# Two-layer transformer trunk with MLA and forgetting attention, dense and MoE FFNs

A Trainium2 kernel in Tile, and a series of changes to it. Each change is traced through the code, then its result is given.

`Stream` loads weight units into 8 raw slots (13 from `experts` on) of 2,048 floats per partition, splits each non-`ada` piece into F32R halves `hi` and `lo`, and hands the pieces to `ws.get` in one fixed order; `ada` pieces are folded into `mod` or the gate rows. `mm3` forms each product from three matmuls on those halves. `mixer` projects the low-rank, forget-gate, query, key and value columns, scores 16 heads and applies the output weights. Layer 0 continues with `dense`, layer 1 with `experts` at capacity 128 and an overflow path. Tile derives all semaphores from the order of the code, and generators held in `aside` place small steps between projections.

## The inputs

The reference program's inputs, by name, type and shape:

~~~text
x: float32 [1, 256, 1024]
c: float32 [1, 1024]
positions: int32 [1, 256]
ada_w: float32 [2, 1024, 6144]
ada_b: float32 [2, 6144]
attn_norm_g: float32 [2, 1024]
w_in: float32 [2, 1024, 1960]
q_norm_g: float32 [2, 256]
w_uq: float32 [2, 256, 768]
kv_norm_g: float32 [2, 128]
w_ukv: float32 [2, 128, 1024]
fox_forget_b: float32 [2, 8]
mla_out_g: float32 [2, 512]
fox_out_g: float32 [2, 512]
w_o: float32 [2, 1024, 1024]
ffn_norm_g: float32 [2, 1024]
dense_w_gate: float32 [1, 1024, 3584]
dense_w_up: float32 [1, 1024, 3584]
dense_w_down: float32 [1, 3584, 1024]
router_w: float32 [1, 1024, 8]
moe_w_gate: float32 [1, 8, 1024, 3584]
moe_w_up: float32 [1, 8, 1024, 3584]
moe_w_down: float32 [1, 8, 3584, 1024]
final_norm_g: float32 [1024]
~~~

## The kernel

This version passes the check below. Parts that the changes do not touch are left out, as marked.

~~~python
import math
from collections import deque
from contextlib import ExitStack
from functools import partial
import numpy as np
import concourse.bass as bass
import concourse.tile as tile
from concourse import mybir
from concourse.bass import ds
from concourse._compat import with_exitstack
F32 = mybir.dt.float32
F32R = mybir.dt.float32r
BF16 = mybir.dt.bfloat16
I32 = mybir.dt.int32
U32 = mybir.dt.uint32
AF = mybir.ActivationFunctionType
ALU = mybir.AluOpType
AX = mybir.AxisListType
P = 128
D = 1024
KD = D // P
S = 256
NB = S // P
H = 8
HD = 64
ROPE = 32
FF = 3584
NF = FF // P
E = 8
CH = 4
FC = FF // CH
NFC = FC // P
DEPTH = 2
EPS = 1e-6
MLA_SCALE = 96.0 ** -0.5
FOX_SCALE = 0.125
NEG = -1.0e30
CAP = P
V_ADAB, V_ATTN, V_FFN, V_QN, V_KVN, V_OUT, V_FB = 0, 48, 56, 64, 66, 67, 75
V_LAYER = 76
C_ID, C_FREQ, C_PHASE, C_SIGN, C_TRI, C_ONES, C_MASK, C_IOTA = 0, 128, 129, 130, 132, 260, 388, 644
C_ALL = 772
RAW = 2048
RAW_BUFS = 8
SPLIT = 1024
GATES = (2, 5)
FIRST = (0, 0)
HELD = ((1, 5),)
SPLIT_BUFS = 4
MORE_BUFS = 5
LAST = 3
AHEAD = (1, 2)
TWO_PI = 2.0 * math.pi
ROUND = 12582912.0
PI_IN = 3.1415925
def _two_pi_parts():
    a = np.float32(6.28125)
    b = np.float32(np.floor((TWO_PI - float(a)) * 2.0 ** 21) / 2.0 ** 21)
    c = np.float32(TWO_PI - float(a) - float(b))
    return float(a), float(b), float(c)
class Stream:
# ... lines 62 to 73 left out
    def extend(self, raws, splits):
        for i in range(MORE_BUFS):
            self.pool_of[self.loaded + i] = raws
        self.bufs += MORE_BUFS
        self.turns.append(splits)
        self.load()
    def load(self, most=None):
# ... lines 81 to 83 left out
        while self.loaded < min(self.oldest + (most or self.bufs), len(self.sources)):
# ... lines 85 to 87 left out
            t = pool.tile([P, RAW], F32, tag="raw", name=f"raw{self.loaded}")
# ... lines 89 to 91 left out
    def prep(self, lazy=False):
# ... lines 93 to 104 left out
        else:
            self.turns.append(self.turns.pop(0))
            pool, *tags, bufs = self.turns[-1]
            hi, lo = (pool.tile([P, SPLIT], F32R, tag=tag, name=f"w{i}", bufs=bufs) for tag in tags)
# ... lines 109 to 113 left out
            self.prepped += 1
    def rest(self, n=None):
        n = len(self.ready) if n is None else n
        while len(self.ready) - len(self.halves) < n:
            u, raw, hi, lo = self.halves.pop(0)
            self.nc.vector.tensor_sub(lo, raw, hi.bitcast(F32))
            self.used(u)
    def used(self, u):
        self.left[u] -= 1
        self.load()
    def pump(self, most=None, need=0, lazy=False):
        n = 0
        while self.next_prep < len(self.pieces) and (most is None or n < most):
            if self.pieces[self.next_prep][3] is None:
                ahead = len(self.turns) - (self.prepped >= self.given + need)
                if self.prepped >= self.released + ahead:
                    break
            self.prep(lazy)
            n += 1
    def idle(self, most):
        self.released = self.given
        self.pump(most)
        self.settle()
    def settle(self, every=False):
        left = []
        for item in self.late:
            if every or item[1] <= 0:
                for put in item[0]() or ():
                    put()
            else:
                item[1] -= 1
                left.append(item)
        self.late = left
    def get(self, n=1):
        self.settle()
        self.released = self.given
        self.pump(need=n)
        self.rest(n)
        self.given += n
        got, self.ready = self.ready[:n], self.ready[n:]
        assert len(got) == n
        return got if n > 1 else got[0]
@with_exitstack
def trunk_kernel(ctx: ExitStack, tc: tile.TileContext, x, c, positions, w_early, w_moe, router_w,
                 vecs, ada_b, final_g, consts, out):
    nc = tc.nc
    keep = ctx.enter_context(tc.tile_pool(name="keep", bufs=1))
    raw_pool = ctx.enter_context(tc.tile_pool(name="raws", bufs=RAW_BUFS))
    split_pool = ctx.enter_context(tc.tile_pool(name="splits", bufs=SPLIT_BUFS))
    tiny = ctx.enter_context(tc.tile_pool(name="tiny", bufs=2))
    row_pool = ctx.enter_context(tc.tile_pool(name="rowp", bufs=1))
    acc_pool = ctx.enter_context(tc.tile_pool(name="accs", bufs=1))
    gate_end = ctx.enter_context(ExitStack())
    gate_pool = gate_end.enter_context(tc.tile_pool(name="gate", bufs=1))
    psum = ctx.enter_context(tc.tile_pool(name="psum", bufs=1, space=bass.MemoryType.PSUM))
    ctx.enter_context(tc.manual_schedule())
    def scratch(shape, dtype, name):
        return tiny.tile(shape, dtype, tag="w2", name=name, bufs=4)
    def bank(tag, shape, name):
        return psum.tile(shape, F32, tag=tag, name=name, bufs={"A": 4, "B": 2, "C": 2}[tag])
    c_sb = keep.tile([P, KD], F32, name="c_sb")
    c_line = acc_pool.tile([1, D], F32, tag="acc", name="c_line")
    cn = keep.tile([P, C_ALL], F32, name="cn")
    vc = keep.tile([P, DEPTH * V_LAYER], F32, name="vc")
    x_sb = keep.tile([P, NB, D], F32, name="x_sb")
    rw = keep.tile([P, KD * E + P - E], F32, name="rw")
    pos_i = keep.tile([P, S], I32, name="pos_i")
    mod = [keep.tile([P, 48], F32, name=f"mod{l}") for l in range(DEPTH)]
    rope_t = keep.tile([P, S], F32, name="rope_t")
    eps = keep.tile([P, 1], F32, name="eps")
    one = keep.tile([P, 1], F32, name="one")
# ... lines 185 to 197 left out
    def vec(l, at, n):
        return vc[:, l * V_LAYER + at:l * V_LAYER + at + n]
    rows = {}
    def row(src, name, pool, at=0, n=D):
        t = pool.tile([P, n], F32, name=name)
        nc.gpsimd.dma_start(t, bass.AP(tensor=src.tensor, offset=src.offset + at, ap=[[0, P], [1, n]]))
        return t
    c_act = keep.tile([P, KD], F32, name="c_act")
# ... lines 206 to 209 left out
    def fold(w, l, section, k):
# ... lines 211 to 222 left out
        if k == 0:
            accs[l, section] = acc_pool.tile([P, D], F32, name="acc")
# ... lines 225 to 230 left out
        def done():
            def add(hf, ps):
                g = rows[l, section][:, hf * 512:hf * 512 + 512]
                nc.vector.tensor_add(g, g, ps)
            adds = []
            for hf in range(2):
                ps = bank(fold_bank[0], [P, 512], "ps_fold")
                nc.tensor.matmul(ps, ones, accs[l, section][:, hf * 512:hf * 512 + 512], start=True, stop=True)
                adds.append(partial(add, hf, ps))
            return adds
        return done
    sources, pieces = [], []
    def unit(src, parts):
        n = sum(size_of(y) for y in parts)
        sources.append((bass.AP(tensor=src[0].tensor, offset=src[0].offset + src[1], ap=[[n, P], [1, n]]), n))
        o = 0
        for y in parts:
            place[y] = (len(sources) - 1, o)
            o += size_of(y)
        return P * n
    place = {}
    order = early_order()
    at = 0
    for parts in early_units():
# ... lines 255 to 262 left out
    for y in moe_order():
        if y in at:
            unit(at[y][:2], at[y][2])
        order.append(y)
    for y in order:
        pieces.append((*place[y], size_of(y), y[1:] if y[0] == "ada" else None))
    ws = Stream(nc, sources, pieces, raw_pool, split_pool, fold)
    def mm3(out_, lh, ll, rh, rl, start, stop):
        nc.tensor.matmul(out_, lh, rh, start=start, stop=False)
        nc.tensor.matmul(out_, lh, rl, start=False, stop=False)
        nc.tensor.matmul(out_, ll, rh, start=False, stop=stop)
    def square_sum(src, dst):
        j = scratch([P, 512], BF16, "junk")
        nc.scalar.activation(j, src, AF.Square, accum_out=dst)
    def row_r(ss, n, name, between=None):
        r = tiny.tile([P, 1], F32, name="r_" + name, bufs=4)
        part = eps
        for i in range(ss.shape[1] - 1):
            m = tiny.tile([P, 1], F32, name="rs_m", bufs=4)
            nc.vector.scalar_tensor_tensor(m, ss[:, i:i + 1], 1.0 / n, part, ALU.mult, ALU.add)
            part = m
        if between:
            between()
        nc.scalar.activation(r, ss[:, -1:], AF.Ln, scale=1.0 / n, bias=part)
        nc.scalar.activation(r, r, AF.Exp, scale=-0.5)
        return r
    def row_diag(ss, n, name, between=None):
        r = row_r(ss, n, name, between)
        dg = tiny.tile([P, P], F32, name="diag", bufs=4)
        nc.vector.tensor_scalar(dg, ident, r, None, ALU.mult)
        return r, dg
    def turned(src, b, dg, ps):
        for kk in range(len(ps)):
            for j in range(2):
                k = 2 * kk + j
                nc.tensor.matmul(ps[kk][:, j, b * P:(b + 1) * P], src[:, b, k * P:(k + 1) * P], dg,
                                 start=True, stop=True)
    def turned_x():
        ps = [bank(tag, [P, 2, S], "ps_nt") for tag in "CCBB"]
        for b in range(NB):
            ss = tiny.tile([P, 2], F32, name="ss", bufs=4)
            for hf in range(2):
                square_sum(x_sb[:, b, hf * 512:hf * 512 + 512], ss[:, hf:hf + 1])
            turned(x_sb, b, row_diag(ss, D, "x")[1], ps)
        return ps
    def scale_of(l, at_g, section, pool, name):
        a = pool.tile([P, KD], F32, name=name)
        nc.vector.scalar_tensor_tensor(a, mod[l][:, section * 8:section * 8 + 8], 1.0,
                                       vec(l, at_g, KD), ALU.add, ALU.mult)
        return a
    def split(hi, lo, src):
        nc.scalar.activation(hi, src, AF.Copy)
        nc.vector.tensor_sub(lo, src, hi.bitcast(F32))
    def modulated_T(l, at_g, sc, sh, ps, hi, lo):
        ws.rest()
        n = len(ps)
        a = scale_of(l, at_g, sc, tiny, "a_col")
        def made(kk):
            hf = scratch([P, 2, S], F32, "hf")
            for j in range(2):
                k = 2 * kk + j
                shift = mod[l][:, sh * KD + k:sh * KD + k + 1]
                if kk % 2:
                    nc.scalar.activation(hf[:, j], ps[kk][:, j], AF.Identity, scale=a[:, k:k + 1], bias=shift)
                else:
                    nc.vector.tensor_scalar(hf[:, j], ps[kk][:, j], a[:, k:k + 1], shift, ALU.mult, ALU.add)
            return hf
# ... lines 330 to 332 left out
                hf.append(made(kk + 2))
            split(hi[:, 2 * kk:2 * kk + 2], lo[:, 2 * kk:2 * kk + 2], hf[kk])
    def first_modulated_T(ps, hi, lo, steps):
        a = tiny.tile([P, KD], F32, name="a_col")
        k, rest = 0, None
        for n, bring in steps:
            bring()
            if rest:
                rest()
            c = slice(k, k + n)
            nc.vector.scalar_tensor_tensor(a[:, c], mod[0][:, KD + k:KD + k + n], 1.0, vec(0, V_ATTN + k, n),
                                           ALU.add, ALU.mult)
            hf = scratch([P, n, S], F32, "hf")
            for j in range(n):
                nc.scalar.activation(hf[:, j], ps[(k + j) // 2][:, (k + j) % 2], AF.Identity,
                                     scale=a[:, k + j:k + j + 1], bias=mod[0][:, k + j:k + j + 1])
            nc.scalar.activation(hi[:, c], hf, AF.Copy)
            rest = partial(nc.vector.tensor_sub, lo[:, c], hf, hi[:, c].bitcast(F32))
            k += n
        rest()
    def close(l, section, acc, parts, n, table=None):
        ps = [bank(tag, [P, 2, S], "ps_nt") for tag in "BBCC"]
        ss = [tiny.tile([P, 2], F32, name="ss", bufs=4) for _ in range(NB)]
        rs = []
        for b in range(NB):
            for hf in range(2):
# ... lines 359 to 364 left out
                square_sum(x_sb[:, b, c], ss[b][:, hf:hf + 1])
            rs.append(row_diag(ss[b], D, "x", ws.rest if b else None))
        if table:
            nc.scalar.preload_act_table_set(table)
# ... lines 369 to 371 left out
    def rope_table():
# ... lines 373 to 375 left out
        nc.vector.tensor_copy(ang[h], pos_i[h])
        nc.vector.tensor_scalar(ang[h], ang[h], cn[h, C_FREQ:C_FREQ + 1], None, ALU.mult)
        nc.vector.tensor_scalar(kf[h], ang[h], 1.0 / TWO_PI, ROUND, ALU.mult, ALU.add)
        nc.vector.tensor_scalar(kf[h], kf[h], -ROUND, None, ALU.add)
        for part in _two_pi_parts():
            nc.vector.scalar_tensor_tensor(ang[h], kf[h], -part, ang[h], ALU.mult, ALU.add)
        nc.vector.tensor_scalar(ang[h], ang[h], cn[h, C_PHASE:C_PHASE + 1], None, ALU.add)
        nc.vector.tensor_scalar(kf[h], ang[h], math.pi, -TWO_PI, ALU.is_gt, ALU.mult)
        nc.vector.tensor_add(ang[h], ang[h], kf[h])
        nc.vector.tensor_scalar(ang[h], ang[h], -PI_IN, PI_IN, ALU.max, ALU.min)
        nc.scalar.activation(rope_t[h], ang[h], AF.Sin, scale=cn[h, C_SIGN:C_SIGN + 1])
    def column_products(hT_hi, hT_lo, ps):
        hi, lo = (x.rearrange("p (k m) -> p k m", k=KD) for x in ws.get())
        for k in range(KD):
            mm3(ps, hi[:, k], lo[:, k], hT_hi[:, k], hT_lo[:, k], k == 0, k == KD - 1)
    def mixer(l, pool, ps_x, loads=None, steps=None):
        hT_hi = pool.tile([P, KD, S], F32R, tag="hi8", name="hT_hi")
        hT_lo = pool.tile([P, KD, S], F32R, tag="lo8", name="hT_lo")
        if steps:
            first_modulated_T(ps_x, hT_hi, hT_lo, steps)
        else:
            modulated_T(l, V_ATTN, 1, 0, ps_x, hT_hi, hT_lo)
        def project(ps):
            column_products(hT_hi, hT_lo, ps)
            after()
        aside = []
        def after():
            ws.idle(2)
            for steps in aside:
                next(steps, None)
        ps_q = bank("A", [P, 2, S], "ps_q")
        ps_k = bank("A", [P, S], "ps_k")
        ps_g = bank("C", [P, S], "ps_g")
        low = [ps_q[:, 0], ps_k, ps_q[:, 1]]
        sq = pool.tile([P, 3, S], F32, tag="sq", name="sq", bufs=1)
        fq = pool.tile([P, H, S], F32, tag="q", name="fq")
        fk = pool.tile([P, H, S], F32, tag="k", name="fk")
        nc.gpsimd.memset(fq[64:96], 1.0)
        nc.gpsimd.memset(fk[64:96], 0.0)
        rot = pool.tile([P, S], F32, name="rot")
        cq_hi = pool.tile([P, 3, S], F32R, name="cq_hi")
        cq_lo = pool.tile([P, 3, S], F32R, name="cq_lo")
        def forget():
            def head_rows(name):
                return pool.tile([P, 3 * P], F32, tag="pr", name=name, bufs=3)[0:8, 0:S]
            z, az = head_rows("fz"), head_rows("faz")
            nc.vector.tensor_scalar(z, ps_g[0:8], vec(l, V_FB, 1)[0:8], None, ALU.add)
            nc.vector.scalar_tensor_tensor(az, z, -1.0, z, ALU.mult, ALU.max)
            nc.vector.tensor_mul(rot[64:P], ps_g[64:P], rope_t[64:P])
            yield
            nc.scalar.activation(az, az, AF.Exp, scale=-1.0)
            nc.scalar.activation(az, az, AF.Ln, bias=one[0:8])
            nc.vector.tensor_add(rot[64:96], rot[64:96], rot[96:P])
            yield
            nc.vector.scalar_tensor_tensor(z, z, 0.0, az, ALU.min, ALU.subtract)
            cum = head_rows("fcum")
            nc.vector.tensor_tensor_scan(cum, ones[0:8, 0:1].to_broadcast([8, S]), z, 0.0, ALU.mult, ALU.add)
            yield
            fp, fn = head_rows("fp"), head_rows("fn")
            nc.vector.tensor_scalar(fp, cum, 1.0 / FOX_SCALE, None, ALU.mult)
            nc.vector.tensor_scalar(fn, cum, -1.0 / FOX_SCALE, None, ALU.mult)
            nc.gpsimd.dma_start(fq[65:66], fp)
            nc.gpsimd.dma_start(fk[64:65], fn)
            nc.gpsimd.dma_start(fk[65:66], cn[0:16, C_ONES:C_ONES + P])
        def norm_low_rank():
            yield
            ps_m = bank("B", [P, 2, S], "ps_m")
            for m in range(2):
                nc.tensor.matmul(ps_m[:, 0], ones, sq[:, m], start=(m == 0), stop=(m == 1))
            nc.tensor.matmul(ps_m[:, 1], ones, sq[:, 2], start=True, stop=True)
            yield
            r = pool.tile([P, 2, S], F32, name="r_lr")
            for m, n in enumerate((256, 128)):
                nc.scalar.activation(r[:, m], ps_m[:, m], AF.Ln, scale=1.0 / n, bias=eps)
            nc.scalar.activation(r, r, AF.Exp, scale=-0.5)
            yield
            cf = pool.tile([P, 3, S], F32, tag="sq", name="cf", bufs=1)
            for m in range(3):
                nc.vector.scalar_tensor_tensor(cf[:, m], low[m],
                                               vec(l, V_QN + m, 1), r[:, m // 2], ALU.mult, ALU.mult)
            yield
            split(cq_hi, cq_lo, cf)
        if steps:
            both = [(ps, *(x.rearrange("p (k m) -> p k m", k=KD) for x in w)) for ps, w in zip((ps_g, low[0]), ws.get(2))]
            for ks in (range(KD - 1), range(KD - 1, KD)):
                for ps, hi, lo in both:
                    for k in ks:
                        mm3(ps, hi[:, k], lo[:, k], hT_hi[:, k], hT_lo[:, k], k == 0, k == KD - 1)
            after()
            nc.sync.dma_start(cn[:, C_TRI:], consts[:, C_TRI:])
        else:
            project(ps_g)
        aside.append(forget())
        for m in range(3):
            if m or not steps:
                project(low[m])
            else:
                after()
            nc.scalar.activation(sq[:, m], low[m], AF.Square)
        aside.append(norm_low_rank())
        for dst in (fq, fk):
            for g in range(2):
                ps = bank("A", [P, 2, S], "ps_f")
                for m in range(2):
                    project(ps[:, m])
                nc.vector.tensor_copy(dst[0:64, 4 * g:4 * g + 4:2], ps[0:64])
                nc.scalar.activation(dst[0:64, 4 * g + 1:4 * g + 4:2], ps[64:P], AF.Copy)
        q, k = None, None
        sums = pool.tile([P, 2, NB, H], F32, name="sums")
        heads = [(1, h) for h in range(H)] + [(0, h) for h in range(H)]
        prob, probT, o_ps = {}, {}, {}
        def score(g, h):
            qt, kt, n, sc = (fq, fk, 96, FOX_SCALE) if g else (q, k, 96, MLA_SCALE)
            ps = bank("A", [P, 3 * P], "ps_s")
            nc.tensor.matmul(ps[:, 0:P], qt[:n, h, 0:P], kt[:n, h, 0:P], start=True, stop=True)
            nc.tensor.matmul(ps[:, P:], qt[:n, h, P:S], kt[:n, h], start=True, stop=True)
            sm = pool.tile([P, 3 * P], F32, name="sm", bufs=2)
            mx = tiny.tile([P, NB], F32, name="mx", bufs=3)
            pr = pool.tile([P, 3 * P], F32, tag="pr", name="pr", bufs=3)
# ... lines 495 to 501 left out
        v = [pool.tile([P, NB, 512], F32, name=f"v{g}") for g in range(2)]
        ps_v = [bank("A", [P, 512], "ps_v") for _ in range(NB)]
        for kk in range(4):
            hi, lo = ws.get()
            for j in range(2):
                kd = 2 * kk + j
                for b in range(NB):
                    t = slice(b * P, (b + 1) * P)
                    mm3(ps_v[b], hT_hi[:, kd, t], hT_lo[:, kd, t], hi[:, j * 512:(j + 1) * 512],
                        lo[:, j * 512:(j + 1) * 512], kd == 0, kd == KD - 1)
            after()
            if kk in AHEAD:
                score(*heads[AHEAD.index(kk)])
# ... lines 515 to 518 left out
        def latent():
            nonlocal q, k
            ws.rest()
            q = pool.tile([P, H, S], F32, tag="q", name="q")
            k = pool.tile([P, H, S], F32, tag="k", name="k")
            nc.vector.tensor_copy(k[64:96], rot[64:96, None, :].to_broadcast([32, H, S]))
            for g in range(2):
                hi, lo = ws.get()
                hi = hi.rearrange("p (h k m) -> p h k m", h=4, k=2)
                lo = lo.rearrange("p (h k m) -> p h k m", h=4, k=2)
                for i in range(2):
                    ps = bank("A", [P, 2, S], "ps_uq")
                    h0 = 4 * g + 2 * i
                    for j in range(2):
                        for m in range(2):
                            mm3(ps[:, j], hi[:, 2 * i + j, m], lo[:, 2 * i + j, m], cq_hi[:, m],
                                cq_lo[:, m], m == 0, m == 1)
                    nc.scalar.activation(q[0:64, h0:h0 + 2], ps[0:64], AF.Copy)
# ... lines 537 to 539 left out
                    nc.vector.tensor_add(q[64:96, h0:h0 + 2], rq[64:96], rq[96:P])
            hi, lo = ws.get()
            hi = hi.rearrange("p (h m) -> p h m", h=H)
            lo = lo.rearrange("p (h m) -> p h m", h=H)
            for i in range(4):
                ps = bank("A", [P, 2, S], "ps_uk")
                for j in range(2):
                    mm3(ps[:, j], hi[:, 2 * i + j], lo[:, 2 * i + j], cq_hi[:, 2], cq_lo[:, 2], True, True)
                if i % 2:
                    nc.vector.tensor_copy(k[0:64, 2 * i:2 * i + 2], ps[0:64])
                else:
                    nc.scalar.activation(k[0:64, 2 * i:2 * i + 2], ps[0:64], AF.Copy)
            for b in range(NB):
                ps = bank("A", [P, 512], "ps_uv")
                t = slice(b * P, (b + 1) * P)
                mm3(ps.rearrange("p (h d) -> p h d", h=H), cq_hi[:, 2, t], cq_lo[:, 2, t],
                    hi[:, :, 64:P], lo[:, :, 64:P], True, True)
                nc.scalar.activation(v[0][:, b], ps, AF.Copy)
        onT_hi = pool.tile([P, KD, S], F32R, tag="hi8", name="onT_hi")
        onT_lo = pool.tile([P, KD, S], F32R, tag="lo8", name="onT_lo")
        def turn(g, h):
            pr = prob.pop((g, h))
            ps = bank("B", [P, 3 * P], "ps_t")
            for i in range(3):
                nc.tensor.transpose(ps[:, i * P:(i + 1) * P], pr[:, i * P:(i + 1) * P], ident)
            pt = pool.tile([P, 3 * P], F32, name="pt", bufs=2)
            nc.scalar.activation(pt, ps, AF.Copy)
            probT[g, h] = pt
        def weigh(g, h):
            if h == 0:
                o_ps[g] = [bank("C", [P, 512], "ps_o") for _ in range(NB)]
            pt = probT.pop((g, h))
            d = slice(h * HD, min(h + 2, H) * HD)
            nc.tensor.matmul(o_ps[g][0][:, d], pt[:, 0:P], v[g][:, 0, d], start=True, stop=True)
            nc.tensor.matmul(o_ps[g][1][:, d], pt[:, P:2 * P], v[g][:, 0, d], start=True, stop=False)
            nc.tensor.matmul(o_ps[g][1][:, d], pt[:, 2 * P:], v[g][:, 1, d], start=False, stop=True)
        o_sb, o_dg = {}, {}
        def group_sums(g):
            rec = pool.tile([P, NB, H], F32, name="rec", bufs=2)
            nc.vector.reciprocal(rec, sums[:, g])
            o_sb[g] = pool.tile([P, NB, 512], F32, name="o_sb")
# ... lines 581 to 585 left out
            for b in range(NB):
                ss = tiny.tile([P, 1], F32, name="ss_o", bufs=4)
                square_sum(o_sb[g][:, b], ss)
                o_dg[g].append(row_diag(ss, 512, "o")[1])
        def group_T(g, between=None):
# ... lines 591 to 593 left out
            def high(kk, j):
                i = 4 * g + 2 * kk + j
                nc.scalar.activation(onT_hi[:, i], ps[kk][:, j], AF.Copy, scale=vec(l, V_OUT + i, 1))
            def low(kk, j):
                i = 4 * g + 2 * kk + j
                nc.vector.scalar_tensor_tensor(onT_lo[:, i], ps[kk][:, j], vec(l, V_OUT + i, 1),
                                               onT_hi[:, i].bitcast(F32), ALU.mult, ALU.subtract)
# ... lines 601 to 608 left out
        def out_part(kd, w, b, hf, start, stop):
            hi, lo = w
            t = slice(b * P, (b + 1) * P)
            c = slice(hf * 512, hf * 512 + 512)
            mm3(acc[b][hf], onT_hi[:, kd, t], onT_lo[:, kd, t], hi[:, c], lo[:, c], start, stop)
        def out_first(kd):
            if not acc:
                acc.extend([bank("A", [P, 512], "ps_w") for _ in range(2)] for _ in range(NB))
            w = ws.get()
            for b in range(NB):
                for hf in range(2):
                    out_part(kd, w, b, hf, kd == 4, False)
# ... lines 621 to 648 left out
    def dense(l, pool, ps_x):
        hT_hi = pool.tile([P, KD, S], F32R, name="dT_hi")
        hT_lo = pool.tile([P, KD, S], F32R, name="dT_lo")
# ... lines 652 to 655 left out
        def down(j, w, b, hf):
            t = slice(b * P, (b + 1) * P)
            c = slice(hf * 512, hf * 512 + 512)
            mm3(acc[b][hf], gs[j][0][:, t], gs[j][1][:, t], w[0][:, c], w[1][:, c], j == 0, j == NF - 1)
        for j in range(NF):
# ... lines 661 to 670 left out
            s = pool.tile([P, S], F32, name="silu", bufs=2)
            nc.scalar.activation(s, ps[:, 0], AF.Silu)
            nc.vector.tensor_mul(s, s, ps[:, 1])
            g_hi = pool.tile([P, S], F32R, name="dg_hi", bufs=LAST + 1)
            g_lo = pool.tile([P, S], F32R, name="dg_lo", bufs=LAST + 1)
# ... lines 676 to 683 left out
    def experts(l, outer, ps_x, rs):
        a = scale_of(l, V_FFN, 4, outer, "a_moe")
        xn = [outer.tile([P, NB, D], BF16, name=f"xn{i}") for i in range(3)]
        ident16 = outer.tile([P, P], BF16, name="ident16")
        tri16 = outer.tile([P, P], BF16, name="tri16")
        ones16 = outer.tile([P, P], BF16, name="ones16")
        for dst, src in ((ident16, ident), (tri16, tri), (ones16, ones)):
            nc.gpsimd.tensor_copy(dst, src)
        posm = outer.tile([P, NB, E], F32, name="posm")
        gates = outer.tile([P, NB, E], F32, name="gates")
        most = outer.tile([P, 1], I32, name="most")
        def shift_col(k):
            return mod[l][:, 24 + k:25 + k]
        back, xe = {}, {}
        def pick(e):
            pk = outer.tile([P, NB, CAP], BF16, name="pick")
# ... lines 700 to 706 left out
            bt = outer.tile([P, S], F32R if e + 1 < E else F32, tag="back", name="back", bufs=2)
# ... lines 708 to 710 left out
        with tc.tile_pool(name="route", bufs=1, reuse_waits="tile") as pool:
            hT = pool.tile([P, KD, S], F32, name="rT")
            rest = [pool.tile([P, D], F32, name="rest", bufs=2) for _ in range(NB)]
# ... lines 714 to 733 left out
            lg = pool.tile([P, NB, E], F32, name="lg")
            top = pool.tile([P, NB, E], F32, name="top")
            ix = pool.tile([P, NB, E], U32, name="ix")
            ixf = pool.tile([P, NB, 2], F32, name="ixf")
            w = outer.tile([P, 4, NB], F32, name="w")
            oh = outer.tile([P, 2, NB, E], F32, name="oh")
            sel = pool.tile([P, NB, E], BF16, name="sel")
# ... lines 741 to 764 left out
            def gating():
                nc.vector.tensor_scalar(w[:, 2], w[:, 1], 1.0, None, ALU.add)
                nc.vector.reciprocal(w[:, 2], w[:, 2])
                nc.vector.tensor_mul(w[:, 3], w[:, 1], w[:, 2])
                of = outer.tile([P, 2, NB, E], F32, name="of")
                for j in range(2):
                    nc.vector.tensor_tensor(of[:, j], oh[:, j],
                                            w[:, 2 + j, :, None].to_broadcast([P, NB, E]), ALU.mult)
                nc.vector.tensor_add(gates, of[:, 0], of[:, 1])
# ... lines 774 to 780 left out
        with tc.tile_pool(name="moe", bufs=1, reuse_waits="tile") as pool:
            def gather(e, pk):
                for k0 in range(0, KD, 2):
                    hi = pool.tile([P, 2, CAP], F32R, name=f"xe_hi{k0}")
                    lo = pool.tile([P, 2, CAP], F32R, name=f"xe_lo{k0}")
# ... lines 786 to 801 left out
            def wide(e, ps):
                for k in range(KD):
                    xe_hi, xe_lo = xe[e][k]
                    hi, lo = ws.get()
                    n = FC // 2
                    for lh, w in ((xe_hi, hi), (xe_hi, lo), (xe_lo, hi)):
                        for hf in range(2):
                            nc.tensor.matmul(ps[hf][:, :n], lh, w[:, hf * n:(hf + 1) * n],
                                             start=(k == 0 and lh is xe_hi and w is hi),
                                             stop=(k == KD - 1 and lh is xe_lo))
                    yield k
            y_ps, jobs = {}, deque()
            def step():
                job = jobs.popleft() if jobs else None
                if job is not None:
                    job()
            def turn(pend):
# ... lines 819 to 821 left out
                if (e, ch) == (E - 1, CH - 1):
                    groups = [(f, min(f + 2, NFC), [pool.tile([P, 2, CAP], F32R, name=f"xe_{w}{f}")
                                                    for w in ("hi", "lo")]) for f in range(0, NFC, 2)]
                else:
                    whole = [pool.tile([P, NFC, CAP], F32R, name=f"g_{w}") for w in ("hi", "lo")]
# ... lines 827 to 852 left out
            def finish(e):
                bt = back.pop(e)
                y = {}
                def gated(hf):
                    y[hf] = [scratch([P, 512], F32, "yt")]
                    nc.vector.tensor_mul(y[hf][0], y_ps[e][hf], rows[l, 5][:, hf * 512:hf * 512 + 512])
                def high(hf):
                    y[hf].append(scratch([P, 512], F32R, "y_hi"))
                    nc.scalar.activation(y[hf][1], y[hf][0], AF.Copy)
                def low(hf):
                    y[hf].append(scratch([P, 512], F32R, "y_lo"))
                    nc.vector.tensor_sub(y[hf][2], y[hf][0], y[hf][1].bitcast(F32))
                def scatter(b, hf):
                    ps = bank("B", [P, 512], "ps_sc")
                    t = slice(b * P, (b + 1) * P)
                    nc.tensor.matmul(ps, bt[:, t], y[hf][1], start=True, stop=False)
                    nc.tensor.matmul(ps, bt[:, t], y[hf][2], start=False, stop=True)
                    xs = x_sb[:, b, hf * 512:hf * 512 + 512]
                    nc.vector.scalar_tensor_tensor(xs, ps, gates[:, b, e:e + 1], xs, ALU.mult, ALU.add)
# ... lines 872 to 876 left out
            def last_rows(e, fg):
# ... lines 878 to 884 left out
                for b in range(NB):
                    ss = tiny.tile([P, 2], F32, name="ss", bufs=4)
# ... lines 887 to 904 left out
            for e in range(E):
                for ch in range(CH):
# ... lines 907 to 915 left out
                    act = pool.tile([P, FC], F32, name="act")
# ... lines 917 to 925 left out
                    for k in wide(e, pu):
                        if k % 2:
                            next(ahead, None)
                        else:
                            step()
                    halves = deque((act[:, hf * n:(hf + 1) * n], pu[hf][:, :n]) for hf in range(2))
                    def product():
                        if halves:
                            h, up = halves.popleft()
                            nc.vector.tensor_mul(h, h, up)
                    new, turned_ = (e, ch, act), iter(())
                    if (e, ch) == (E - 1, CH - 1):
# ... lines 938 to 940 left out
                        product()
                    for f in down(pend) if pend is not None else ():
                        if f >= 2:
                            next(turned_, None)
# ... lines 945 to 957 left out
            fg = raw_pool.tile([P, RAW], F32, tag="raw", name="fg")[:, :D]
            nc.sync.dma_start(fg, bass.AP(tensor=final_g.tensor, offset=final_g.offset, ap=[[0, P], [1, D]]))
            for _ in down(pend):
                pass
            return last_rows(E - 1, fg)
    def overflow(l, hT, posm, gating, gates, most, late):
        n = nc.values_load(most[0:1, 0:1], min_val=0, max_val=S)
        with tc.If(n > CAP):
# ... lines 966 to 969 left out
            def rows_of(e, o, n_):
                return wall[ds(e, 1), o:o + P * n_].rearrange("a (p n) -> p (a n)", p=P)
            with tc.For_i(0, E, 1) as e:
                acc = [[bank("A", [P, 512], "ps_oa") for _ in range(2)] for _ in range(NB)]
                for ch in range(CH):
# ... lines 975 to 982 left out
                    for f in range(NFC):
                        c = slice(f * P, (f + 1) * P)
                        ps = bank("B", [P, 2, S], "ps_og")
                        for i, g in enumerate("gu"):
                            w = acc_pool.tile([P, KD, P], F32, tag=("c_row", "acc")[i], name=f"o{g}")
                            for k in range(KD):
                                nc.sync.dma_start(w[:, k], src[g, k][:, c])
                            for k in range(KD):
                                nc.tensor.matmul(ps[:, i], w[:, k], hT[:, k], start=(k == 0),
# ... lines 992 to 995 left out
                        w = acc_pool.tile([P, D], F32, tag="c_row", name="od")
                        nc.sync.dma_start(w, src["d", f])
                        for hf in range(2):
                            for b in range(NB):
# ... lines 1000 to 1011 left out
    def gate_row(l, section):
        pool = gate_pool if section == 2 else row_pool
        rows[l, section] = pool.tile([P, D], F32, tag=f"gate{section}", name=f"gate{section}_{l}")
        nc.sync.dma_start(rows[l, section],
                          bass.AP(tensor=ada_b.tensor, offset=ada_b.offset + l * 6 * D + section * D,
                                  ap=[[0, P], [1, D]]))
    nc.sync.dma_start(vc, vecs)
    ws.load(1)
    nc.sync.dma_start(x_sb, x.rearrange("(b p) d -> p b d", p=P))
    ws.load()
    c_row = acc_pool.tile([P, D], F32, name="c_row")
    c_wide = row_pool.tile([P, KD, P], F32, tag="gate5", name="c_wide")
    every = tiny.tile([1, P], F32, tag="diag", name="every", bufs=4)
    nc.gpsimd.memset(every, 1.0)
    nc.gpsimd.memset(c_wide, 0.0)
    nc.vector.tensor_copy(c_wide[:, :, 0:1], c_act.rearrange("p (k o) -> p k o", o=1))
    for hf in range(2):
        ps = bank("A", [P, 512], "ps_c")
        c = slice(hf * 512, hf * 512 + 512)
        nc.tensor.matmul(ps, every, c_line[:, c], start=True, stop=True)
        nc.scalar.activation(c_row[:, c], ps, AF.Copy)
    rope_table()
    nc.scalar.preload_act_table_set("natural_log_exp_and_others")
    ws.pump(2)
    ps_x = turned_x()
    def last():
        ws.pump(3)
        ws.rest()
        ws.pump(1)
    steps = [(2, partial(ws.pump, n)) for n in (2, 4, 4)] + [(1, partial(ws.pump, 2)), (1, last)]
    def more_loads():
        nc.sync.dma_start(rw[:, :KD * E], router_w.rearrange("p k e -> p (k e)"))
        gate_row(0, 2)
        gate_row(0, 5)
    with tc.tile_pool(name="mix0", bufs=1, reuse_waits="tile") as pool:
        ps_x, _ = mixer(0, pool, ps_x, more_loads, steps)
    gate_row(1, 2)
    with tc.tile_pool(name="ffn0", bufs=1, reuse_waits="tile") as pool:
        ps_x, _ = dense(0, pool, ps_x)
    gate_row(1, 5)
    with tc.tile_pool(name="mix1", bufs=1, reuse_waits="tile") as pool:
        ps_x, rs = mixer(1, pool, ps_x)
    gate_end.close()
    more_raws = ctx.enter_context(tc.tile_pool(name="raws2", bufs=MORE_BUFS, reuse_waits="tile"))
    ws.extend(more_raws, (acc_pool, "c_row", "acc", 1))
    with tc.tile_pool(name="ffn1", bufs=1, reuse_waits="tile") as outer:
        experts(1, outer, ps_x, rs)
def size_of(piece):
    return FC if piece[0] in ("g", "u") else 1024
def woven(pieces, folds):
    out, n = [], 0
    for i, x in enumerate(pieces):
        out.append(x)
        upto = (i + 1) * len(folds) // len(pieces)
        out += folds[n:upto]
        n = upto
    return out
def ada(l, *sections):
    return [("ada", l, s, k) for s in sections for k in range(KD)]
def early_order():
    order = [("ada", 0, s, k) for k in range(KD) for s in (1, 0)]
    order[14:] = [("in", 0, 0, 3), ("ada", 0, 0, KD - 1), ("in", 0, 0, 0), ("ada", 0, 1, KD - 1)]
    for l in range(DEPTH):
        into = [("in", l, u, m) for u, m in [(0, 3)] + [(u, m) for u in range(4) for m in range(3 + (u > 0))]]
        into = [y for y in into if y not in order]
        low = [("uq", l, 0), ("uq", l, 1), ("ukv", l)]
        wo = [("wo", l, k) for k in (4, 5, 6, 7, 0, 1, 2, 3)]
        if l == 0:
            order += woven(into, ada(0, 4, 3)) + low + ada(0, 2) + wo
            ffn = []
            for j in range(NF):
                ffn += [("dg", j), ("du", j)]
                if 0 < j < NF - LAST + 1:
                    ffn.append(("dd", j - 1))
            order += woven(ffn, ada(0, 5) + ada(1, 2, 4, 1, 0, 3))
            order += [("dd", NF - LAST + i) for i in range(LAST)]
        else:
            order += woven(into, ada(1, 5)) + low + wo
    return order
def early_units():
    units, half = [], {}
    alone = (("in", 0, 0, 3), ("in", 0, 0, 0), ("ada", 0, 0, KD - 1), ("ada", 0, 1, KD - 1))
    for x in early_order():
        kind = x[0] == "ada"
        if x in alone:
            units.append([x])
        elif kind in half:
            half.pop(kind).append(x)
        else:
            units.append([x])
            half[kind] = units[-1]
    return units
def moe_units(e, ch):
    g, u = ([(w, e, ch, k) for k in range(KD)] for w in "gu")
    d = [("d", e, ch, f) for f in range(NFC)]
    return [w[i:i + 2] for w in (g, u, d) for i in range(0, len(w), 2)]
def moe_order():
    order, prev = [], []
    for e in range(E):
        for ch in range(CH):
            order += [(w, e, ch, k) for w in "gu" for k in range(KD)] + prev
            prev = [("d", e, ch, f) for f in range(NFC)]
    return order + prev
MOE_CHUNK = P * (2 * KD * FC + NFC * D)
def lay_out(inputs):
    f = {k: np.asarray(v) for k, v in inputs.items()}
    def stationary(w):
        k, n = w.shape
        return w.reshape(k // P, P, n // P, P).transpose(2, 1, 0, 3)
    def moving(w):
        k, n = w.shape
        return w.reshape(k // P, P, n)
    part = {}
    for l in range(DEPTH):
        a = f["ada_w"][l].reshape(P, KD, 6, D)
        for _, _, s, k in ada(l, *range(6)):
            part["ada", l, s, k] = (a[:, k, s] if s in GATES else
                                    a[:, :, s, k * P:(k + 1) * P] if (l, s) == FIRST else
                                    a[:, :, s, k * P:(k + 1) * P].transpose(2, 0, 1).reshape(P, D))
        w = f["w_in"][l]
        kr = w[:, 384:416]
        misc = np.concatenate([w[:, 1952:1960], np.zeros((D, 56), w.dtype), kr, kr[:, 16:], kr[:, :16]], 1)
        for u, x in enumerate((np.concatenate([w[:, :384], misc], 1), w[:, 416:928], w[:, 928:1440])):
            for m, y in enumerate(stationary(x)):
                part["in", l, u, m] = y
        x = moving(w[:, 1440:1952])
        for m in range(4):
            part["in", l, 3, m] = x[2 * m:2 * m + 2].transpose(1, 0, 2)
        x = f["w_uq"][l].reshape(256, H, 96)
        x = np.concatenate([x, x[:, :, 80:96], x[:, :, 64:80]], 2).reshape(2, P, H, P).transpose(1, 2, 0, 3)
        for g in range(2):
            part["uq", l, g] = x[:, 4 * g:4 * g + 4]
        part["ukv", l] = f["w_ukv"][l]
        for k, y in enumerate(moving(f["w_o"][l])):
            part["wo", l, k] = y
    for name, x in (("dg", stationary(f["dense_w_gate"][0])), ("du", stationary(f["dense_w_up"][0])),
                    ("dd", moving(f["dense_w_down"][0]))):
# ... lines 1149 to 1158 left out
    def joined(units):
        return np.concatenate([np.concatenate([part[x].reshape(P, -1) for x in u], 1).reshape(-1)
                               for u in units])
    w_early = joined(early_units())
    w_moe = joined([u for e in range(E) for ch in range(CH) for u in moe_units(e, ch)])
    def col(a):
        return a.reshape(-1, P).T
    vecs = []
    for l in range(DEPTH):
# ... lines 1168 to 1173 left out
    i = np.arange(P)
    cn = np.zeros((P, C_ALL), np.float32)
    cn[:, C_ID:C_ID + P] = np.eye(P)
    cn[:, C_TRI:C_TRI + P] = i[:, None] < i[None, :]
    cn[:, C_ONES:C_ONES + P] = 1.0
    cn[:, C_MASK + P:C_MASK + 2 * P] = np.where(i[None, :] <= i[:, None], 0.0, NEG)
    cn[:, C_IOTA:C_IOTA + P] = i[None, :]
    half = ROPE // 2
    freq = (np.float32(10000.0) ** (-np.arange(half, dtype=np.float32) / np.float32(half))).astype(np.float32)
    cn[64:, C_FREQ] = np.tile(freq, 4)
    cn[64:96, C_PHASE] = math.pi / 2
    cn[:, C_SIGN] = 1.0
    cn[96:112, C_SIGN] = -1.0
    return {
        "x": f["x"].reshape(S, D), "c": f["c"].reshape(P, KD),
        "positions": f["positions"].reshape(S), "w_early": w_early, "w_moe": w_moe,
        "router_w": moving(f["router_w"][0]).transpose(1, 0, 2), "vecs": vecs, "ada_b": f["ada_b"].reshape(-1),
        "final_g": f["final_norm_g"], "consts": cn,
    }
def kernel(**inputs):
# ... lines 1194 to 1198 left out
    for name, a in lay_out(inputs).items():
        a = np.ascontiguousarray(a)
        arrays[f"in_{name}_dram"] = a
        args.append(nc.dram_tensor(f"in_{name}_dram", a.shape, mybir.dt.from_np(a.dtype),
                                   kind="ExternalInput").ap())
    args.append(nc.dram_tensor("out_0_dram", (S, D), F32, kind="ExternalOutput").ap())
    with _tile.TileContext(nc) as tc:
        trunk_kernel(tc, *args)
    r = _run(nc, [arrays], core_ids=[0])
    return r.results[0]["out_0_dram"].reshape(1, S, D)
~~~

## The check

Each version is built for the chip and then run in the instruction-level simulator with its race detector on. The run must end, and the outputs must be finite and agree with the reference within bounds. A version can fail by a data race (a PSUM bank conflict among them), a semaphore race, a deadlock, NaN or inf, wrong values, a read of memory that it has not written, or a refusal by the build. The simulator fills memory that was never written with NaN and refuses most reads of bytes that still belong to an earlier tile. Tile gives a tile its slot at its first write; tiles of one tag take their slots in the order in which the code first writes them, while other ready work may be reordered; a deadlock over slots is found when the kernel is built.

## Change 1, to the kernel above

~~~diff
--- before.py
+++ after.py
@@ -336,9 +336,7 @@
         a = tiny.tile([P, KD], F32, name="a_col")
         k, rest = 0, None
         for n, bring in steps:
-            bring()
-            if rest:
-                rest()
+            bring(rest)
             c = slice(k, k + n)
             nc.vector.scalar_tensor_tensor(a[:, c], mod[0][:, KD + k:KD + k + n], 1.0, vec(0, V_ATTN + k, n),
                                            ALU.add, ALU.mult)
@@ -436,7 +434,6 @@
             nc.vector.tensor_scalar(fn, cum, -1.0 / FOX_SCALE, None, ALU.mult)
             nc.gpsimd.dma_start(fq[65:66], fp)
             nc.gpsimd.dma_start(fk[64:65], fn)
-            nc.gpsimd.dma_start(fk[65:66], cn[0:16, C_ONES:C_ONES + P])
         def norm_low_rank():
             yield
             ps_m = bank("B", [P, 2, S], "ps_m")
@@ -455,22 +452,10 @@
                                                vec(l, V_QN + m, 1), r[:, m // 2], ALU.mult, ALU.mult)
             yield
             split(cq_hi, cq_lo, cf)
-        if steps:
-            both = [(ps, *(x.rearrange("p (k m) -> p k m", k=KD) for x in w)) for ps, w in zip((ps_g, low[0]), ws.get(2))]
-            for ks in (range(KD - 1), range(KD - 1, KD)):
-                for ps, hi, lo in both:
-                    for k in ks:
-                        mm3(ps, hi[:, k], lo[:, k], hT_hi[:, k], hT_lo[:, k], k == 0, k == KD - 1)
-            after()
-            nc.sync.dma_start(cn[:, C_TRI:], consts[:, C_TRI:])
-        else:
-            project(ps_g)
+        project(ps_g)
         aside.append(forget())
         for m in range(3):
-            if m or not steps:
-                project(low[m])
-            else:
-                after()
+            project(low[m])
             nc.scalar.activation(sq[:, m], low[m], AF.Square)
         aside.append(norm_low_rank())
         for dst in (fq, fk):
@@ -1034,11 +1019,18 @@
     nc.scalar.preload_act_table_set("natural_log_exp_and_others")
     ws.pump(2)
     ps_x = turned_x()
-    def last():
-        ws.pump(3)
+    def bring(n, rest):
+        ws.pump(n)
+        if rest:
+            rest()
+    def bring_last(rest):
+        nc.sync.dma_start(cn[:, C_TRI:], consts[:, C_TRI:])
+        rest()
+        ws.rest()
+        ws.pump(2)
         ws.rest()
         ws.pump(1)
-    steps = [(2, partial(ws.pump, n)) for n in (2, 4, 4)] + [(1, partial(ws.pump, 2)), (1, last)]
+    steps = [(2, partial(bring, n)) for n in (2, 4, 4)] + [(1, partial(bring, 3)), (1, bring_last)]
     def more_loads():
         nc.sync.dma_start(rw[:, :KD * E], router_w.rearrange("p k e -> p (k e)"))
         gate_row(0, 2)
@@ -1077,7 +1069,7 @@
         low = [("uq", l, 0), ("uq", l, 1), ("ukv", l)]
         wo = [("wo", l, k) for k in (4, 5, 6, 7, 0, 1, 2, 3)]
         if l == 0:
-            order += woven(into, ada(0, 4, 3)) + low + ada(0, 2) + wo
+            order += into[:4] + woven(into[4:], ada(0, 4) + ada(0, 3)[:2]) + low + ada(0, 2) + wo[:4] + ada(0, 3)[2:] + wo[4:]
             ffn = []
             for j in range(NF):
                 ffn += [("dg", j), ("du", j)]
@@ -1090,7 +1082,7 @@
     return order
 def early_units():
     units, half = [], {}
-    alone = (("in", 0, 0, 3), ("in", 0, 0, 0), ("ada", 0, 0, KD - 1), ("ada", 0, 1, KD - 1))
+    alone = (("ukv", 0), ("ukv", 1), ("in", 0, 0, 3), ("in", 0, 0, 0), ("ada", 0, 0, KD - 1), ("ada", 0, 1, KD - 1))
     for x in early_order():
         kind = x[0] == "ada"
         if x in alone:
~~~

The change reorders layer 0's early pieces and units, projects `ps_g` and `low[0]` separately, loads `cn[:, C_TRI:]` in `bring_last`, and drops the ones DMA into `fk[65:66]`. Two things are to be checked: whether `score`'s softmax is the same with `fk[65:66]` at the memset's 0.0, and whether every column of `mod[0]` is folded, from a loaded raw unit, before its first reader.

Each call of `mixer` sets `fq[64:96]` to 1.0 and `fk[64:96]` to 0.0; `forget` then puts `cum / 0.125` into `fq[65:66]` and `-cum / 0.125` into `fk[64:65]`. With `fk[65:66]` at 0.0 the scaled score gains `-cum[key]`, where a row of ones gives `cum[query] - cum[key]`. The two differ by one number for all keys of a query. The row maximum in `mx` moves by that number too, so the softmax is the same.

`ws.pump(2)` and the first three steps prepare 4, 8 and 12 pieces before columns 0-1, 2-3 and 4-5 are read; `bring(3)` reaches 15 and `bring_last` 18, which completes sections 1 and 0. The guard in `pump` meets the two `in` pieces with `prepped` 0 and 1 against `released` 0, exactly as in the kernel's `last`. Section 4 and the rest of section 3 precede `wo[4:]`, and pieces are prepared in order, so they are folded before `dense`. A paired unit closes three places later at most, well inside the 8-unit window of `load`.

Verdict: it passes the check.

Result: the version passed the check.

## Change 2, on top of change 1

~~~diff
--- before.py
+++ after.py
@@ -434,6 +434,7 @@
             nc.vector.tensor_scalar(fn, cum, -1.0 / FOX_SCALE, None, ALU.mult)
             nc.gpsimd.dma_start(fq[65:66], fp)
             nc.gpsimd.dma_start(fk[64:65], fn)
+            nc.gpsimd.dma_start(fk[65:66], cn[0:16, C_ONES:C_ONES + P])
         def norm_low_rank():
             yield
             ps_m = bank("B", [P, 2, S], "ps_m")
@@ -452,10 +453,21 @@
                                                vec(l, V_QN + m, 1), r[:, m // 2], ALU.mult, ALU.mult)
             yield
             split(cq_hi, cq_lo, cf)
-        project(ps_g)
+        if steps:
+            both = [(ps, *(x.rearrange("p (k m) -> p k m", k=KD) for x in w)) for ps, w in zip((ps_g, low[0]), ws.get(2))]
+            for ks in (range(KD - 1), range(KD - 1, KD)):
+                for ps, hi, lo in both:
+                    for k in ks:
+                        mm3(ps, hi[:, k], lo[:, k], hT_hi[:, k], hT_lo[:, k], k == 0, k == KD - 1)
+            after()
+        else:
+            project(ps_g)
         aside.append(forget())
         for m in range(3):
-            project(low[m])
+            if m or not steps:
+                project(low[m])
+            else:
+                after()
             nc.scalar.activation(sq[:, m], low[m], AF.Square)
         aside.append(norm_low_rank())
         for dst in (fq, fk):
@@ -1069,7 +1081,7 @@
         low = [("uq", l, 0), ("uq", l, 1), ("ukv", l)]
         wo = [("wo", l, k) for k in (4, 5, 6, 7, 0, 1, 2, 3)]
         if l == 0:
-            order += into[:4] + woven(into[4:], ada(0, 4) + ada(0, 3)[:2]) + low + ada(0, 2) + wo[:4] + ada(0, 3)[2:] + wo[4:]
+            order += woven(into, ada(0, 4, 3)) + low + ada(0, 2) + wo
             ffn = []
             for j in range(NF):
                 ffn += [("dg", j), ("du", j)]
@@ -1082,7 +1094,7 @@
     return order
 def early_units():
     units, half = [], {}
-    alone = (("ukv", 0), ("ukv", 1), ("in", 0, 0, 3), ("in", 0, 0, 0), ("ada", 0, 0, KD - 1), ("ada", 0, 1, KD - 1))
+    alone = (("in", 0, 0, 3),)
     for x in early_order():
         kind = x[0] == "ada"
         if x in alone:
@@ -1118,8 +1130,7 @@
         a = f["ada_w"][l].reshape(P, KD, 6, D)
         for _, _, s, k in ada(l, *range(6)):
             part["ada", l, s, k] = (a[:, k, s] if s in GATES else
-                                    a[:, :, s, k * P:(k + 1) * P] if (l, s) == FIRST else
-                                    a[:, :, s, k * P:(k + 1) * P].transpose(2, 0, 1).reshape(P, D))
+                                    a[:, :, s, k * P:(k + 1) * P].transpose(2, 1, 0).reshape(P, D))
         w = f["w_in"][l]
         kr = w[:, 384:416]
         misc = np.concatenate([w[:, 1952:1960], np.zeros((D, 56), w.dtype), kr, kr[:, 16:], kr[:, :16]], 1)
~~~

The change restores the ones DMA, the joint `ps_g` and `low[0]` products and the older piece order, leaves one unit alone, and stores all non-gate `ada` pieces transposed `(2, 1, 0)`. Two things are to be checked: whether the units `early_units` now pairs are loaded and freed in time for `ws`, and whether `fold` reads each `ada` piece in the element order `lay_out` gives it.

With only `("in", 0, 0, 3)` alone, units 0 to 6 are the first 14 `ada` pieces, unit 7 is that piece, unit 8 holds `("ada", 0, 0, 7)` and `("ada", 0, 1, 7)`, and unit 9 holds `("in", 0, 0, 0)` and `("in", 0, 0, 1)`. Finishing units 0 and 1 lets `load` bring in units 8 and 9, long before pieces 15 to 18 are prepared. Later halves also meet their partners within a few places, so the pairing holds.

`lay_out` views weight row 8p + k as `a[p, k]`. The version it starts from stores most non-gate pieces by `transpose(2, 0, 1)`, which leaves that row at free position 8p + k. The new `transpose(2, 1, 0)` puts it at 128k + p. The two agree only where 7p = 127k, for 2 of the 1,024 rows. For `FIRST` even the partition changes, from row index p to output column. No line of `fold`, `c_act`, `c_wide` or `c_row` is in the diff, so the values of `c` keep their old positions and multiply other rows' weights. Scales and shifts in `mod` are wrong, and so is the output.

Verdict: it gives wrong values.

Result: the version gave wrong values.

~~~text
output 0 (1, 256, 1024): relative error 9.576e-01 (under 2e-2 is asked for); farthest at (0, 237, 197): -3.076023578643799 for 3.997192621231079
~~~

## Change 3, on top of change 1

~~~diff
--- before.py
+++ after.py
@@ -434,6 +434,7 @@
             nc.vector.tensor_scalar(fn, cum, -1.0 / FOX_SCALE, None, ALU.mult)
             nc.gpsimd.dma_start(fq[65:66], fp)
             nc.gpsimd.dma_start(fk[64:65], fn)
+            nc.gpsimd.dma_start(fk[65:66], cn[0:16, C_ONES:C_ONES + P])
         def norm_low_rank():
             yield
             ps_m = bank("B", [P, 2, S], "ps_m")
@@ -452,10 +453,21 @@
                                                vec(l, V_QN + m, 1), r[:, m // 2], ALU.mult, ALU.mult)
             yield
             split(cq_hi, cq_lo, cf)
-        project(ps_g)
+        if steps:
+            both = [(ps, *(x.rearrange("p (k m) -> p k m", k=KD) for x in w)) for ps, w in zip((ps_g, low[0]), ws.get(2))]
+            for ks in (range(KD - 1), range(KD - 1, KD)):
+                for ps, hi, lo in both:
+                    for k in ks:
+                        mm3(ps, hi[:, k], lo[:, k], hT_hi[:, k], hT_lo[:, k], k == 0, k == KD - 1)
+            after()
+        else:
+            project(ps_g)
         aside.append(forget())
         for m in range(3):
-            project(low[m])
+            if m or not steps:
+                project(low[m])
+            else:
+                after()
             nc.scalar.activation(sq[:, m], low[m], AF.Square)
         aside.append(norm_low_rank())
         for dst in (fq, fk):
~~~

The change restores the ones DMA into `fk[65:66]` and computes layer 0's `ps_g` and `low[0]` together from one `ws.get(2)`, keeping the newer piece order. Two things are to be checked: whether `ws.get(2)` returns the two matching pieces in split slots that stay theirs until both products have read them, and whether `cn`'s `C_ONES` columns are written before the DMA in `forget` reads them.

The pieces `("in", 0, 0, 3)` and `("in", 0, 0, 0)` are the first two non-`ada` pieces, at places 14 and 16 counted from 0. With the first `ws.pump(2)` the steps prepare 18 pieces, and `bring_last` calls `ws.rest()` behind both, so their `lo` halves exist. `get` returns `self.ready[:2]`, and `zip` pairs them with `ps_g` and `low[0]` in that order. During this `get`, `released` is 0, and `pump` admits a non-`ada` piece only while `prepped` is below `released + ahead`, at most `len(self.turns)`. Turns rotate, so no admitted piece takes the turns of these two. `released` becomes 2 only in `after()`, behind all 2 x 8 x 3 = 48 matmuls. Both groups are open at once, but `ps_g` has tag C and `low[0]` tag A; by the Trainium skill's page "PSUM — Partial Sum Buffer", a group's first matmul clears bits only in its own bank.

`bring_last` issues the load of `cn[:, C_TRI:]` inside `first_modulated_T`, which `mixer` calls before it appends `forget()`. The DMA comes four `after()` calls later and waits for that load. Layer 1 reads the same filled columns, all 1.0.

Verdict: it passes the check.

Result: the version passed the check.

## Change 4, to the kernel above

~~~diff
--- before.py
+++ after.py
@@ -436,7 +436,6 @@
             nc.vector.tensor_scalar(fn, cum, -1.0 / FOX_SCALE, None, ALU.mult)
             nc.gpsimd.dma_start(fq[65:66], fp)
             nc.gpsimd.dma_start(fk[64:65], fn)
-            nc.gpsimd.dma_start(fk[65:66], cn[0:16, C_ONES:C_ONES + P])
         def norm_low_rank():
             yield
             ps_m = bank("B", [P, 2, S], "ps_m")
~~~

The change removes from `forget` the DMA that writes ones into `fk[65:66]`, so that row keeps what the memset of `fk[64:96]` put there. Two things are to be checked: whether `fk[65:66]` is written in both layers before the matmuls of `score` read it, and whether each query's softmax is the same when the `fp` row of `fq` is multiplied by 0.0 instead of 1.0.

`nc.gpsimd.memset(fk[64:96], 0.0)` stands unconditionally in `mixer`, so it runs on the new `fk` tile of each layer. `forget` later overwrites only `fk[64:65]`. `score` reads `kt[:n, h]` with n = 96: rows 0 to 63 come from the projection copies, row 64 from the `fn` DMA, and rows 65 to 95 from the memset. All of these writes are issued before the first `score`, and Tile makes its matmuls wait for them, so row 65 is a written 0.0.

`fq[64:96]` is 1.0 except row 65, which holds `fp`, that is `cum / 0.125`. Row 64 gives 1.0 times `-cum[key] / 0.125`, row 65 now gives `cum[query] / 0.125` times 0.0, and rows 66 to 95 give 0. After `FOX_SCALE` of 0.125 a score carries `-cum[key]` in place of `cum[query] - cum[key]`. The missing `cum[query]` is the same number for every key of that query, and the row's maximum, kept in `mx`, moves by it too. Each exponent and each row sum is unchanged, up to rounding.

Verdict: it passes the check.

Result: the version passed the check.
